# Transformer layer: gated-decay attention, then a SiLU-gated feed-forward block, in split fp32

A Trainium2 kernel in raw Bass, and a series of changes to it. Each change is traced through the code, then its result is given.

The kernel runs one layer with the operands of its main matmuls split into a float32r high half (Scalar engine copy) and a low half (Vector engine subtraction). In the feed-forward block each `Unit` takes seven products from four weight blocks, `B11`, `B12`, `B22` and `B21`, which sync loads into six 1024-column slots of `raw`. The Vector engine adds blocks in place four times per unit and counts these in `t_sum`. Part n of a group has its high half in `ring(0, n)` and its low half in `ring(1, n)`, two places each, counted by `t_hi` and `t_lo`; PE counts its reads in `highs_read` and `product`. Sync reloads a slot when a count shows that the slot's readers are done; the first group has two units and every later one four.

## The inputs

The reference program's inputs, by name, type and shape:

~~~text
x: float32 [1, 512, 2048]
norm_mix: float32 [1, 2048]
fox_w_in: float32 [1, 2048, 3076]
fox_b_f: float32 [1, 4]
fox_w_out: float32 [1, 1024, 2048]
sb_w_in: float32 [0, 2048, 3072]
sb_w_out: float32 [0, 1024, 2048]
diff_w_in: float32 [0, 2048, 3072]
diff_lambda_q1: float32 [0, 128]
diff_lambda_k1: float32 [0, 128]
diff_lambda_q2: float32 [0, 128]
diff_lambda_k2: float32 [0, 128]
diff_subln: float32 [0, 256]
diff_w_out: float32 [0, 1024, 2048]
norm_ffn: float32 [1, 2048]
ffn_w_gate_up: float32 [1, 2048, 11264]
ffn_w_down: float32 [1, 5632, 2048]
final_norm: float32 [2048]
~~~

## The kernel

This version passes the check below. Parts that the changes do not touch are left out, as marked.

~~~python
from contextlib import ExitStack
import concourse.bass as bass
from concourse import mybir
F32 = mybir.dt.float32
F32R = mybir.dt.float32r
ALU = mybir.AluOpType
ACT = mybir.ActivationFunctionType
AX = mybir.AxisListType.X
P = 128
SLAB = 2048
RAW = 3
RING = 2
BANK = 512
RMS_EPS = 1e-6
FLT_MAX = 3.4028234e38
QK, VV = 4, 2
PER_HEAD = QK + VV
PASSES = ((0, 0), (0, 1), (1, 0))
class At:
    def __init__(self, off, per=0, i=0):
        assert per % (RAW * RING) == 0
        self.off, self.per, self.i = off, per, i
        self.raw, self.ring = off % RAW, off % RING
    def count(self, more=0):
        return self.per * self.i + (self.off + more)
    def landed(self):
        return (16 * (self.per // RAW)) * self.i + 16 * (self.off // RAW + 1)
    def plus(self, j):
        return At(self.off + j, self.per, self.i)
HALF = 256
QK8 = 8
PART = 1024
G0_PARTS, G_PARTS = 26, 36
G0_PRODUCTS, G_PRODUCTS = 22, 32
G0_HIGHS, G_HIGHS = 18, 28
def counted(first, per, r, more):
    return more if r is None else per * r + (first + more)
class Unit:
    def __init__(self, r, u):
        self.r, self.u = r, u
        self.nth = u - 2 if r is None else u
        self.first = 4 + 7 * self.nth if r is None else 7 * u
    def part(self, e):
        return counted(G0_PARTS, G_PARTS, self.r, self.first + e + 1)
    def product(self, e):
        return counted(G0_PRODUCTS, G_PRODUCTS, self.r, self.first + e + 1)
    def sums(self, j):
        return counted(8, 16, self.r, 4 * self.nth + j)
    def combined(self, j):
        return counted(8, 16, self.r, 4 * self.nth + j)
    def copied(self, j):
        return counted(4, 8, self.r, 2 * self.nth + j)
    def silu(self, j):
        return 2 + 2 * self.nth + j if self.r is None else 8 * self.r + (6 + 2 * self.nth + j)
    def act(self):
        return counted(4, 4, self.r, self.u + 1)
LOADS_0 = {("B11", 2): (0, 1), ("B12", 2): (1, 1), ("B22", 2): (4, 2), ("B21", 2): (5, 2),
           ("B11", 3): (2, 2), ("B12", 3): (3, 2), ("B22", 3): (4, 3), ("B21", 3): (5, 3),
           ("gate", 0): (2, 1), ("gate", 1): (3, 1), ("up", 0): (4, 1), ("up", 1): (5, 1),
           ("down", 0): (1, 2), ("down", 1): (0, 2), ("down", 2): (4, 4), ("down", 3): (3, 3),
           ("down", 4): (5, 4), ("down", 5): (2, 3), ("down", 6): (4, 5), ("down", 7): (3, 4)}
LOADS = {("B11", 0): (0, 1), ("B12", 0): (1, 1), ("B22", 0): (4, 1), ("B21", 0): (5, 1),
         ("B11", 1): (2, 1), ("B12", 1): (3, 1), ("B22", 1): (4, 2), ("B21", 1): (5, 2),
         ("B11", 2): (0, 2), ("B12", 2): (1, 2), ("B22", 2): (4, 3), ("B21", 2): (5, 3),
         ("B11", 3): (2, 2), ("B12", 3): (3, 2), ("B22", 3): (4, 4), ("B21", 3): (5, 4),
         ("down", 0): (1, 3), ("down", 1): (0, 3), ("down", 2): (4, 5), ("down", 3): (3, 3),
         ("down", 4): (5, 5), ("down", 5): (2, 3), ("down", 6): (4, 6), ("down", 7): (3, 4)}
SLOT_LOADS_0 = (2, 2, 3, 4, 5, 4)
SLOT_LOADS = (3, 3, 3, 4, 6, 5)
def fox_layer(nc, x, norm_mix, w_in, b_f, w_out, norm_ffn, w_gu, w_down, norm_out, out):
    _, S, D = x.shape
    H = b_f.shape[1]
    A = w_out.shape[1]
    HD = A // H
    F = w_down.shape[1]
    NT, ND = S // P, D // P
    NH = HD // P
    NK = A // P
    NC = D // BANK
    OWN = (3, 2)
    G = 4
    GROUPS = F // P // G
    FFN = 3 * G
    SCALE = HD ** -0.5
    FIRST_WO = PER_HEAD * H
    FIRST_FFN = FIRST_WO + 2 * NC
    SLABS = FIRST_FFN + FFN * GROUPS
    TRI = NT * (NT + 1) // 2 * P
# ... lines 89 to 93 left out
    PT_BANKS = len(pt_cols)
# ... lines 95 to 100 left out
    with ExitStack() as ctx:
        def sb(name, shape, dt=F32):
            return ctx.enter_context(nc.sbuf_tensor(name, shape, dt))
        def sem(name):
            return ctx.enter_context(nc.semaphore(name))
        def f32(ap):
            return ap.bitcast(F32)
        with nc.sbuf_tensor("gain_out", [P, D], F32) as gain_out:
# ... lines 109 to 113 left out
        with ExitStack() as later:
            def over(name, cols, dt=F32):
                return later.enter_context(nc.sbuf_tensor(name, [P, cols], dt))
# ... lines 117 to 129 left out
        xres = xres_flat[:].rearrange("p (t d) -> p t d", d=D)
        qk = [[sb(f"{w}T_{n}", [P, NH, S], F32R) for n in ("hi", "lo")] for w in "qk"]
        v = [sb(f"v_{n}", [P, NT, HD], F32R) for n in ("hi", "lo")]
        pT = [sb(f"pT_{n}", [P, TRI], F32R) for n in ("hi", "lo")]
        vT = sb("vT", [P, NH, S])
        decay_h = sb("decay_h", [P, S], F32R)
        tmp = sb("tmp", [P, 4, BANK])
        decay_t = sb("decay_t", [P, S], F32R)
        decay_s = sb("decay_s", [P, S], F32R)
        bound = sb("bound", [P, P])
        wf = sb("wf", [P, ND, H])
        rows = sb("rows", [P, H, 4])
        row_of = sb("row_of", [P, 8])
        head_of = sb("head_of", [P, H])
        bf_all = sb("bf_all", [P, H])
        bf = sb("bf", [P, 1])
        negmax = sb("negmax", [P, NT])
        rowsum = sb("rowsum", [P, NT])
        rinv = sb("rinv", [P, NT])
        sb("mixer_rest", [P, 248])
        ident = sb("ident", [P, P])
        half = sb("half", [P, 1])
        sumsq = sb("sumsq", [P, NT, NC])
        pairs = sb("pairs", [P, 2])
        var = sb("var", [P, NT])
        rstd = sb("rstd", [P, NT])
        warm = f32(decay_s[:])
        ps = ctx.enter_context(nc.psum_tensor("ps", [P, 8, BANK], F32))
        PROJ = (0, 1)
        PVB = (2, 3)
        GATE = PVB[0]
        SC = (4, 5, 6, 7)
        YB = ((0, 1, 7, 4), (2, 3, 5, 6))
        GU = ((2, 3), (0, 1))
        def flat(t):
            return t[:, :, :].rearrange("p a b -> p (a b)")
        h_ffn = [flat(t).rearrange("p (h k t) -> p h k t", k=ND, t=HALF) for t in hT]
        def quarter(part, h, second):
            return flat(hT[part])[:, (2 * h + second) * SLAB:(2 * h + second + 1) * SLAB]
# ... lines 169 to 175 left out
        SEVEN = ((A11, 0), (S1, 1), (S2, 0), (S4, 2), (S3, 0), (A12, 3), (A22, 0))
        def bank_of(u, which):
            return (PROJ + PVB)[(u + which) % 4]
        def slot(n):
            return flat(raw)[:, n * PART:(n + 1) * PART]
        def ring(part, n):
            return split[part][:, 0, (n % 2) * PART:(n % 2 + 1) * PART]
        def parts(r, more):
            return counted(G0_PARTS, G_PARTS, r, more)
        def products_done(r, more):
            return counted(G0_PRODUCTS, G_PRODUCTS, r, more)
        def highs(r, more):
            return counted(G0_HIGHS, G_HIGHS, r, more)
        def y_before(r):
            return NT * NC if r is None else NT * NC * r + 2 * NT * NC
        def n_unit_parts(r):
            return G0_HIGHS if r is None else G_HIGHS
        def place(r, name, i):
            return (LOADS_0 if r is None else LOADS)[name, i]
        def wait_loaded(eng, r, name, i):
            n, nth_load = place(r, name, i)
            eng.wait_ge(part_in[n], 16 * nth_load if r is None else (16 * SLOT_LOADS[n]) * r
                        + 16 * (SLOT_LOADS_0[n] + nth_load))
        def units(r):
            return [Unit(r, u) for u in range(2 if r is None else 0, G)]
        x_in = [sem(f"x_in{i}") for i in range(NT)]
# ... lines 202 to 235 left out
        masked = sem("masked")
        max_ready = sem("max_ready")
        exp_done = sem("exp_done")
        inv_ready = sem("inv_ready")
        p_ready = sem("p_ready")
        vt_done = sem("vt_done")
        v_hi = sem("v_hi")
        v_ready = sem("v_ready")
        pt_done = sem("pt_done")
        pt_hi = sem("pt_hi")
        pt_ready = sem("pt_ready")
        pv_done = sem("pv_done")
        o_hi = sem("o_hi")
        o_ready = sem("o_ready")
        t_sum = sem("t_sum")
        t_hi = sem("t_hi")
        t_lo = sem("t_lo")
        highs_read = sem("highs_read")
        product = sem("product")
        s_sum = sem("s_sum")
        s_hi = sem("s_hi")
        s_lo = sem("s_lo")
        q_copied = sem("q_copied")
        combined = sem("combined")
        y_done = sem("y_done")
        added = sem("added")
        silu_done = sem("silu_done")
        a_done = sem("a_done")
        a_hi = sem("a_hi")
        a_ready = sem("a_ready")
        block = ctx.enter_context(nc.Block())
        def tmp_row(tb):
            return tmp[:, :, :].rearrange("p a b -> p (a b)")[:, p_at[tb]:p_at[tb] + (tb + 1) * P]
        def pad(part):
            return oT[0][:, part * 4:(part + 1) * 4, :].rearrange("p a b -> p (a b)").rearrange(
                "p (k n) -> p k n", n=P)
        def own_chunks(norm, tb, q):
            return NT * sum(OWN[:norm]) + OWN[norm] * tb + q + 1
        def shared_chunks(norm, tb, q):
            return NT * (norm * NC - sum(OWN[:norm])) + (NC - OWN[norm]) * tb + q - OWN[norm] + 1
        def wait_normalised(eng, norm, tb, q):
            if q < OWN[norm]:
                eng.wait_ge(h_ready, own_chunks(norm, tb, q))
            else:
                eng.wait_ge(h_pool, shared_chunks(norm, tb, q))
        DOWN = [(cb, tb) for cb in range(NC) for tb in range(NT)]
        LAST_DOWN = DOWN[:NT * (NC - 2)] + [(2, 0), (2, 1), (3, 0), (3, 1), (2, 2), (3, 2), (2, 3), (3, 3)]
        def nth(cb, tb, last=True):
            return (LAST_DOWN if last else DOWN).index((cb, tb)) + 1
        def down_bank(cb, tb, last):
            return (PROJ + PVB)[tb] if last and cb == NC - 1 else SC[tb]
# ... lines 287 to 292 left out
        def squared(cb, tb):
            return NT + NT * NC + nth(cb, tb)
        def weighed(cb, tb):
            return [at for at in LAST_DOWN if at[0] < NC - 1].index((cb, tb)) + 1
        def y(tb, cb):
            return xres[:, tb, cb * BANK:(cb + 1) * BANK]
        def turned(norm, tb, q):
            if norm == 0 and tb == 1:
                return (PROJ + PVB)[q], 0
            before = tb - 1 if norm or tb != 2 else 0
            return (YB[0] if norm else SC)[q], NT * NC * norm + NC * before + q + 1 if tb else 0
        def turned_to(part, norm, tb, q):
            if norm:
                return h_ffn[part][:, tb // 2, 4 * q:4 * q + 4, (tb % 2) * P:(tb % 2 + 1) * P]
            return hT[part][:, 4 * q:4 * q + 4, tb * P:(tb + 1) * P]
# ... lines 308 to 319 left out
        LAST_RAW, LAST_RING = (0, 2, 1, 0), (1, 0, 1, 0)
        LAST_LANDED = (16 * 13, 16 * 12, 16 * 12, 16 * 14)
        LAST = FIRST_FFN + 2
        def slab(halves, at, part, tile, cols):
            return halves[part][:, at.ring, tile * cols:(tile + 1) * cols]
        @block.sync
        def _(sp):
            def load(at, view, source, first=False):
                if not first:
                    sp.wait_ge(lo_ready, at.count(1 - RAW))
                sp.dma_start(view, source).then_inc(raw_in[at.raw], 16)
            def tile_of(at, cols):
                return raw[:, at.raw, :].rearrange("p (k n) -> p k n", n=cols)
# ... lines 333 to 357 left out
            def load_part(r, name, i):
                n, _ = place(r, name, i)
                if name == "down":
                    cb, second = divmod(i, 2)
                    k = 2 * second if r is None else G * r + (G + 2 * second)
                    source = w_down_v[:, bass.ds(k, 2), cb * BANK:(cb + 1) * BANK]
                    view = slot(n).rearrange("p (k n) -> p k n", n=BANK)
                else:
                    if r is None and name in ("gate", "up"):
                        up, second, u = name == "up", i, 1
                    else:
                        up, second, u = name in ("B12", "B22"), name in ("B21", "B22"), i
                    col = u * P + up * F if r is None else (G * P) * r + (G * P + u * P + up * F)
                    source = w_gu_v[:, QK8 * second:QK8 * second + QK8, bass.ds(col, P)]
                    view = slot(n).rearrange("p (k n) -> p k n", n=P)
                sp.dma_start(view, source).then_inc(part_in[n], 16)
            def load_units(r):
                every = units(r)
                if r is None:
                    sp.wait_ge(lo_ready, FIRST_FFN)
                    load_part(r, "gate", 0)
                    load_part(r, "gate", 1)
                    sp.wait_ge(lo_ready, FIRST_FFN + 1)
                    load_part(r, "up", 0)
                    load_part(r, "up", 1)
                    sp.wait_ge(lo_ready, FIRST_FFN + 2)
                    load_part(r, "B11", 2)
                    load_part(r, "B12", 2)
                    for n, (name, u) in enumerate((("B11", 3), ("B12", 3), ("B22", 2), ("B21", 2))):
                        sp.wait_ge(t_lo, n + 1)
                        load_part(r, name, u)
                else:
                    for n, name, u in ((1, "B12", 0), (2, "B11", 0), (5, "B21", 0), (6, "B11", 1), (7, "B22", 0),
                                       (8, "B12", 1)):
                        sp.wait_ge(t_lo, parts(r, n - 8))
                        load_part(r, name, u)
                for at in every[:-1]:
                    u, end = at.u, at.u == G - 2
                    sp.wait_ge(t_sum, at.sums(3))
                    load_part(r, "B22", u + 1)
                    if not (end and is_last(r)):
                        sp.wait_ge(t_lo, at.part(4))
                        load_part(r, *(("down", 0) if end else ("B12", u + 2)))
                    sp.wait_ge(t_sum, at.sums(4))
                    load_part(r, "B21", u + 1)
                    sp.wait_ge(t_lo, at.part(6))
                    if not (end and is_last(r)):
                        load_part(r, *(("down", 1) if end else ("B11", u + 2)))
            def is_last(r):
                return isinstance(r, int) and r == GROUPS - 2
            def load_group(r):
                load_units(r)
                at = units(r)[-1]
                sp.wait_ge(t_sum, at.sums(3))
                load_part(r, "down", 2)
                sp.wait_ge(t_lo, at.part(4))
                load_part(r, "down", 3)
                sp.wait_ge(t_sum, at.sums(4))
                load_part(r, "down", 4)
                sp.wait_ge(t_lo, at.part(6))
                load_part(r, "down", 5)
                for i in (6, 7):
                    sp.wait_ge(t_lo, parts(r, n_unit_parts(r) + i - 3))
                    load_part(r, "down", i)
            def load_last(cb):
                n = LAST_RAW[cb]
                sp.dma_start(raw[:, n, :].rearrange("p (k n) -> p k n", n=BANK),
                             w_down_v[:, (GROUPS - 1) * G:GROUPS * G, cb * BANK:(cb + 1) * BANK]
                             ).then_inc(raw_in[n], 16)
            load_group(None)
            with sp.Fori(0, GROUPS - 2) as r:
                load_group(r)
            load_units(GROUPS - 2)
            load_last(0)
            at = units(GROUPS - 2)[-1]
            sp.wait_ge(t_sum, at.sums(4))
            load_last(1)
            sp.wait_ge(t_lo, at.part(6))
            load_last(2)
            sp.wait_ge(lo_ready, LAST + 1)
            load_last(3)
            for tb in range(NT):
                for q, ready, count in ((1, out_act, 1), (3, out_dve, 1), (0, out_dve, 2), (2, out_act, 2)):
                    sp.wait_ge(ready, 2 * tb + count)
                    sp.dma_start(out_v[:, tb, q * BANK:(q + 1) * BANK], y(tb, q)).then_inc(out_done, 16)
            sp.wait_ge(out_done, 16 * NT * NC)
        @block.gpsimd
        def _(pool):
            nc.gpsimd.memset(warm, 0.0).then_inc(const_set, 1)
            nc.gpsimd.memset(half[:], -0.5).then_inc(const_set, 1)
            nc.gpsimd.memset(ident[:], 0.0).then_inc(const_set, 1)
            nc.gpsimd.memset(bound[:], FLT_MAX).then_inc(const_set, 1)
            nc.gpsimd.memset(rows[:], 0.0).then_inc(const_set, 1)
            pool.wait_ge(const_set, 5)
            nc.gpsimd.affine_select(out=ident[:], in_=ident[:], compare_op=ALU.not_equal, fill=1.0, base=0,
                                    pattern=[[-1, P]], channel_multiplier=1).then_inc(const_set, 1)
            for part in range(2):
                nc.gpsimd.memset(oT[0][:, part * 4:(part + 1) * 4, :].bitcast(F32), 0.0).then_inc(const_set, 1)
            nc.gpsimd.affine_select(out=bound[:], in_=bound[:], compare_op=ALU.is_ge, fill=-FLT_MAX, base=0,
                                    pattern=[[-1, P]], channel_multiplier=1).then_inc(const_set, 1)
            nc.gpsimd.affine_select(out=rows[:], in_=rows[:], compare_op=ALU.not_equal, fill=1.0, base=0,
                                    pattern=[[-32, H], [-1, 4]], channel_multiplier=1).then_inc(const_set, 1)
            steps = 0
            def step(ins):
                nonlocal steps
                steps += 1
                ins.then_inc(var_step, 1)
                pool.wait_ge(var_step, steps)
            for norm in range(2):
                for tb in range(NT):
                    v1 = var[:, tb:tb + 1]
                    if norm == 0:
                        pool.wait_ge(sq_done, tb + 1)
                        total = sumsq[:, tb, 0:1]
                    else:
                        pool.wait_ge(sq_done, NT + NT * NC * norm - NT + tb + 1)
                        step(nc.gpsimd.tensor_tensor(out=pairs[:], in0=sumsq[:, tb, 0:2], in1=sumsq[:, tb, 2:4],
                                                     op=ALU.add))
                        step(nc.gpsimd.tensor_tensor(out=v1, in0=pairs[:, 0:1], in1=pairs[:, 1:2], op=ALU.add))
                        total = v1
                    step(nc.gpsimd.tensor_scalar(v1, total, 1.0 / D, RMS_EPS, ALU.mult, ALU.add))
                    nc.gpsimd.tensor_tensor(out=rstd[:, tb:tb + 1], in0=v1, in1=half[:],
                                            op=ALU.pow).then_inc(rstd_ready, 1)
                    if tb == 0:
                        pool.wait_ge(gain_in, 16 * (norm + 1))
                    for q in range(OWN[norm], NC):
                        pool.wait_ge(scaled, shared_chunks(norm, tb, q))
                        nc.gpsimd.tensor_tensor(out=tmp[:, q, :], in0=tmp[:, q, :],
                                                in1=gain[:, q * BANK:(q + 1) * BANK],
                                                op=ALU.mult).then_inc(h_pool, 1)
            pool.wait_ge(gain_in, 16 * 3)
            for cb, tb in LAST_DOWN:
                v1 = var[:, tb:tb + 1]
                pool.wait_ge(sq_done, squared(cb, tb))
                if cb < NC - 1:
                    nc.gpsimd.tensor_tensor(out=y(tb, cb), in0=y(tb, cb), in1=gain_out[:, cb * BANK:(cb + 1) * BANK],
                                            op=ALU.mult).then_inc(weighted, 1)
                if cb == NC - 2:
                    step(nc.gpsimd.tensor_tensor(out=v1, in0=sumsq[:, tb, 0:1], in1=sumsq[:, tb, 1:2], op=ALU.add))
                    step(nc.gpsimd.tensor_tensor(out=v1, in0=v1, in1=sumsq[:, tb, 2:3], op=ALU.add))
                    step(nc.gpsimd.tensor_scalar(v1, v1, 1.0 / D, RMS_EPS, ALU.mult, ALU.add))
                if cb == NC - 1:
                    step(nc.gpsimd.tensor_scalar(v1, sumsq[:, tb, 3:4], 1.0 / D, v1, ALU.mult, ALU.add))
                    nc.gpsimd.tensor_tensor(out=rstd[:, tb:tb + 1], in0=v1, in1=half[:],
                                            op=ALU.pow).then_inc(rstd_ready, 1)
        CONSTS = 10
        @block.scalar
        def _(act):
            def split_hi(at, first=False):
                act.wait_ge(raw_in[at.raw], at.landed())
                if not first:
                    wait_used(act, at.plus(-RING))
                nc.scalar.activation(split[0][:, at.ring, :], raw[:, at.raw, :], ACT.Copy).then_inc(hi_ready, 1)
# ... lines 511 to 535 left out
            def take_pT(h):
                for b in range(PT_BANKS):
                    act.wait_ge(pt_done, PT_BANKS * h + (b + 1))
                    nc.scalar.activation(pT[0][:, b * BANK:b * BANK + pt_cols[b]], ps[:, SC[b], 0:pt_cols[b]],
                                         ACT.Copy).then_inc(pt_hi, 1)
            def take_o(h):
                for d in range(NH):
                    act.wait_ge(pv_done, NH * h + (d + 1))
                    nc.scalar.activation(oT[0][:, h * NH + d, :], ps[:, PVB[d], :], ACT.Copy).then_inc(o_hi, 1)
            def take_qk(h, at, j):
                wait_used(act, at.plus(j))
                nc.scalar.activation(qk[j // NH][0][:, j % NH, :], ps[:, PROJ[j % 2], :], ACT.Copy,
                                     scale=SCALE if j < NH else 1.0).then_inc(qk_hi, 1)
# ... lines 549 to 619 left out
            def square(count, cb, tb, scratch):
                act.wait_ge(added, count)
                nc.scalar.activation(scratch, y(tb, cb),
                                     ACT.Square, accum_out=sumsq[:, tb, cb:cb + 1]).then_inc(sq_done, 1)
# ... lines 624 to 636 left out
                    split_hi(wo.plus(2 * NC + 1))
                    scale(1, tb)
                if tb:
                    take_hT(1, tb - 1)
                if tb < NT - 1:
                    scale(1, tb)
            take_hT(1, NT - 1)
            def finish(tb):
                act.wait_ge(rstd_ready, NT * 2 + tb + 1)
                for cb in (1, 2):
                    act.wait_ge(weighted, weighed(cb, tb))
                    nc.scalar.activation(y(tb, cb), y(tb, cb), ACT.Copy,
                                         scale=rstd[:, tb:tb + 1]).then_inc(out_act, 1)
            def part_hi(r, n, source):
                if n >= 2:
                    if n - 2 < n_unit_parts(r):
                        act.wait_ge(highs_read, highs(r, n - 1))
                    elif n % 2 == 0:
                        act.wait_ge(product, products_done(r, n_unit_parts(r) + (n - n_unit_parts(r)) // 2))
                    else:
                        act.wait_ge(y_done, y_before(r) + NT * ((n - n_unit_parts(r)) // 2))
                elif r is None:
                    wait_used(act, At(FIRST_FFN))
                elif n == 0:
                    act.wait_ge(product, products_done(r, 0))
                else:
                    act.wait_ge(y_done, y_before(r))
                nc.scalar.activation(ring(0, n), source, ACT.Copy).then_inc(t_hi, 1)
            def plain_hi(r, n, name, i):
                wait_loaded(act, r, name, i)
                part_hi(r, n, slot(place(r, name, i)[0]))
            def sum_hi(at, e):
                act.wait_ge(t_sum, at.sums((0, 1, 2, 0, 3, 0, 4)[e]))
                part_hi(at.r, at.first + e, slot(place(at.r, "B12" if e == 4 else "B11", at.u)[0]))
            def down_hi(r, i):
                plain_hi(r, n_unit_parts(r) + i, "down", i)
            def copy_q(at, j):
                act.wait_ge(product, at.product(j))
                act.wait_ge(combined, at.combined(0))
                nc.scalar.activation(qq[:, j * HALF:(j + 1) * HALF], ps[:, bank_of(at.u, j), 0:HALF],
                                     ACT.Copy).then_inc(q_copied, 1)
            def gate_one(at):
                act.wait_ge(combined, at.combined(4))
                nc.scalar.activation(ga[:, 0:HALF], ga[:, 0:HALF], ACT.Silu).then_inc(silu_done, 1)
            def gate_two(at):
                act.wait_ge(product, at.product(6))
                nc.scalar.activation(ga[:, HALF:S], ps[:, bank_of(at.u, 0), 0:HALF], ACT.Silu).then_inc(silu_done, 1)
            def act_hi(r, f, source):
                act.wait_ge(a_done, counted(4, 4, r, f + 1))
                nc.scalar.activation(aT[0][:, f, :], source, ACT.Copy).then_inc(a_hi, 1)
            def unit(at, before, then):
# ... lines 688 to 691 left out
                if before:
                    act_hi(at.r, before.u, ga[:, :])
                plain_hi(at.r, at.first + 3, "B22", at.u)
                copy_q(at, 1)
                sum_hi(at, 4)
# ... lines 697 to 709 left out
            def is_last(r):
                return isinstance(r, int) and r == GROUPS - 2
            def all_units(r):
                every = units(r)
                for at, before, then in zip(every, [None] + every[:-1], every[1:] + [None]):
                    unit(at, before, then)
# ... lines 716 to 742 left out
            def fourth_piece(i):
                act.wait_ge(s_sum, 24 + 3 * i + 3)
                if i == 0:
                    wait_used(act, At(FIRST_FFN + 1))
                nc.scalar.activation(S4[0][:, i * S:(i + 1) * S], qq[:], ACT.Copy).then_inc(s_hi, 1)
# ... lines 748 to 785 left out
        def _(dve):
            def split_lo(at):
                dve.wait_ge(hi_ready, at.count(1))
                nc.vector.tensor_tensor(split[1][:, at.ring, :], raw[:, at.raw, :],
                                        f32(split[0][:, at.ring, :]), ALU.subtract).then_inc(lo_ready, 1)
# ... lines 791 to 834 left out
            def take_o(h):
                for d in range(NH):
                    dve.wait_ge(o_hi, NH * h + (d + 1))
                    nc.vector.tensor_tensor(oT[1][:, h * NH + d, :], ps[:, PVB[d], :],
                                            f32(oT[0][:, h * NH + d, :]), ALU.subtract).then_inc(o_ready, 1)
            def take_qk(h, j):
                dve.wait_ge(qk_hi, QK * h + (j + 1))
                hi, lo = (part[:, j % NH, :] for part in qk[j // NH])
                nc.vector.scalar_tensor_tensor(lo, ps[:, PROJ[j % 2], :], SCALE if j < NH else 1.0, f32(hi),
                                               ALU.mult, ALU.subtract).then_inc(qk_done, 1)
# ... lines 845 to 883 left out
            nc.vector.tensor_scalar(row_of[:, 6:8], row_of[:, 2:4], -1.0, None, ALU.mult).then_inc(stat, 1)
            nc.vector.tensor_tensor(row_of[:, 4:5], row_of[:, 0:1], row_of[:, 1:2], ALU.add).then_inc(stat, 1)
            nc.vector.tensor_tensor(row_of[:, 5:6], row_of[:, 2:3], row_of[:, 3:4], ALU.add).then_inc(stat, 1)
            z, soft, logs, cum, mixed = tmp[:, 0, :], tmp[:, 3, :], tmp[:, 1, :], tmp[:, 2, :], tmp[:, 3, :]
            dve.wait_ge(bf_in, 16)
# ... lines 889 to 892 left out
            dve.wait_ge(f_done, 1)
            nc.vector.tensor_scalar(z, ps[:, GATE, :], bf[:, 0:1], None, ALU.add).then_inc(gate_v, 1)
            dve.wait_ge(gate_s, 3)
            nc.vector.scalar_tensor_tensor(logs, z, 0.0, soft, ALU.min, ALU.subtract).then_inc(gate_v, 1)
            dve.wait_ge(gate_v, 2)
            nc.vector.memset(z, 1.0).then_inc(gate_v, 1)
            dve.wait_ge(gate_v, 3)
            nc.vector.tensor_tensor_scan(cum, z, logs, 0.0, ALU.mult, ALU.add).then_inc(gate_v, 1)
            dve.wait_ge(gate_v, 4)
            nc.vector.tensor_copy(decay_h[:], cum).then_inc(gate_v, 1)
# ... lines 903 to 905 left out
            nc.vector.tensor_scalar(mixed, f32(decay_h[:]), row_of[:, 0:1], row_of[:, 5:6], ALU.mult,
                                    ALU.add).then_inc(gate_v, 1)
            nc.vector.tensor_scalar(z, f32(decay_h[:]), row_of[:, 6:7], row_of[:, 4:5], ALU.mult,
                                    ALU.add).then_inc(gate_v, 1)
            dve.wait_ge(gate_v, 8)
            nc.vector.scalar_tensor_tensor(decay_t[:], logs, row_of[:, 1:2], mixed, ALU.mult,
                                           ALU.add).then_inc(gate_v, 1)
            nc.vector.scalar_tensor_tensor(decay_s[:], logs, row_of[:, 7:8], z, ALU.mult,
                                           ALU.add).then_inc(gate_v, 1)
            dve.wait_ge(gate_v, 10)
            head(At(0, PER_HEAD, 0), 0, head_of[:, 0:1])
# ... lines 917 to 923 left out
            take_o(H - 1)
            def add(count, cb, bank, tb):
                dve.wait_ge(y_done, count)
                part = y(tb, cb)
                nc.vector.tensor_tensor(part, ps[:, bank, :], part, ALU.add).then_inc(added, 1)
            split_lo(wo.plus(2))
            for cb in range(NC - 1):
# ... lines 931 to 959 left out
            def part_lo(r, n, source):
                dve.wait_ge(t_hi, parts(r, n + 1))
                if n >= 2:
                    if n - 2 < n_unit_parts(r):
# ... lines 964 to 972 left out
                else:
                    dve.wait_ge(y_done, y_before(r))
                nc.vector.tensor_tensor(ring(1, n), source, f32(ring(0, n)), ALU.subtract).then_inc(t_lo, 1)
            def named_lo(r, n, name, i):
                part_lo(r, n, slot(place(r, name, i)[0]))
            def unit_lo(at, e):
                named_lo(at.r, at.first + e, ("B11", "B11", "B11", "B22", "B12", "B21", "B11")[e], at.u)
            def down_lo(r, i):
                named_lo(r, n_unit_parts(r) + i, "down", i)
            def sum_of(at, into, other):
                x1, x2 = (slot(place(at.r, name, at.u)[0]) for name in (into, other))
                nc.vector.tensor_tensor(x1, x1, x2, ALU.add).then_inc(t_sum, 1)
            def first_sum(at):
                dve.wait_ge(t_lo, at.part(0))
                wait_loaded(dve, at.r, "B12", at.u)
                sum_of(at, "B11", "B12")
            def second_sum(at):
                dve.wait_ge(t_lo, at.part(1))
                wait_loaded(dve, at.r, "B22", at.u)
                sum_of(at, "B11", "B22")
            def combine(at, out, j, in0, in1, op):
                nc.vector.tensor_tensor(out, in0, in1, op).then_inc(combined, 1)
            def bank(at, which):
                return ps[:, bank_of(at.u, which), 0:HALF]
            def act_out(r, f, count):
                dve.wait_ge(silu_done, count)
                nc.vector.tensor_tensor(ga[:], ga[:], cc[:], ALU.mult).then_inc(a_done, 1)
            def act_lo(r, f, source):
                dve.wait_ge(a_hi, counted(4, 4, r, f + 1))
                nc.vector.tensor_tensor(aT[1][:, f, :], source, f32(aT[0][:, f, :]),
                                        ALU.subtract).then_inc(a_ready, 1)
            def unit(at, before, then):
                unit_lo(at, 1)
                second_sum(at)
                if before:
                    act_out(at.r, before.u, before.silu(2))
                unit_lo(at, 2)
                if before:
                    act_lo(at.r, before.u, ga[:])
                elif at.r is None:
                    act_lo(None, 0, ga[:])
                    act_lo(None, 1, cc[:])
                    dve.wait_ge(a_ready, 2)
                unit_lo(at, 3)
                dve.wait_ge(t_sum, at.sums(2))
                sum_of(at, "B12", "B22")
                dve.wait_ge(q_copied, at.copied(2))
                dve.wait_ge(product, at.product(2))
                dve.wait_ge(a_done, counted(4, 4, at.r, at.u))
                nc.vector.tensor_tensor(cc[:, 0:HALF], qq[:, HALF:2 * HALF], bank(at, 0),
                                        ALU.subtract).then_inc(combined, 1)
                unit_lo(at, 4)
                dve.wait_ge(product, at.product(3))
                dve.wait_ge(combined, at.combined(1))
                nc.vector.tensor_tensor(cc[:, 0:HALF], bank(at, 2), cc[:, 0:HALF], ALU.add).then_inc(combined, 1)
                unit_lo(at, 5)
                dve.wait_ge(t_lo, at.part(2))
                sum_of(at, "B11", "B21")
                dve.wait_ge(product, at.product(4))
                nc.vector.tensor_tensor(cc[:, HALF:S], qq[:, HALF:2 * HALF], bank(at, 0),
                                        ALU.subtract).then_inc(combined, 1)
                unit_lo(at, 6)
                dve.wait_ge(product, at.product(5))
                dve.wait_ge(a_ready, counted(4, 4, at.r, at.u))
                nc.vector.tensor_tensor(ga[:, 0:HALF], bank(at, 3), qq[:, 0:HALF], ALU.add).then_inc(combined, 1)
                if then:
                    unit_lo(then, 0)
                    first_sum(then)
                elif is_last(at.r):
                    last_lo(0)
                else:
                    down_lo(at.r, 0)
            def is_last(r):
                return isinstance(r, int) and r == GROUPS - 2
            def all_units(r):
                every = units(r)
                for at, before, then in zip(every, [None] + every[:-1], every[1:] + [None]):
                    unit(at, before, then)
            def group(r, following):
                all_units(r)
                at = units(r)[-1]
                down_lo(r, 1)
                act_out(r, at.u, at.silu(2))
# ... lines 1056 to 1066 left out
            def last_lo(cb):
                dve.wait_ge(hi_ready, LAST + cb + 1)
                nc.vector.tensor_tensor(split[1][:, LAST_RING[cb], :], raw[:, LAST_RAW[cb], :],
                                        f32(split[0][:, LAST_RING[cb], :]), ALU.subtract).then_inc(lo_ready, 1)
            def step(out, in0, in1, op):
                nc.vector.tensor_tensor(out, in0, in1, op).then_inc(s_sum, 1)
            def low(out, source, hi, count):
                dve.wait_ge(s_hi, count)
                nc.vector.tensor_tensor(out, source, hi, ALU.subtract).then_inc(s_lo, 1)
# ... lines 1076 to 1093 left out
            def third_low(i):
                c = slice(i * S, (i + 1) * S)
                low(S3[1][:, c], qq[:], f32(S3[0][:, c]), 3 * i + 3)
# ... lines 1097 to 1140 left out
        def _(pe):
# ... lines 1142 to 1158 left out
            ALL = slice(0, S)
            EARLY, LATE = slice(0, S // 2), slice(S // 2, S)
            def project(at, bank, tokens=ALL, tiles=range(ND)):
                pe.wait_ge(lo_ready, at.count(1))
                return products(ps[:, bank, tokens], lambda part, k: slab(split, at, part, k, P),
                                lambda part, k: hT[part][:, k, tokens], tiles, first=tiles[0] == 0,
                                last=tiles[-1] == ND - 1)
# ... lines 1166 to 1220 left out
            def stay_warm(n):
                for _ in range(n):
                    ins = nc.tensor.matmul(ps[:, PROJ[0], :], warm[:, 0:P], warm, start=True, stop=True)
                ins.then_inc(warmed, 1)
            padded = [pad(0), pad(1)]
            def gate(tokens, tiles):
                return products(ps[:, GATE, tokens], lambda part, k: padded[part][:, k, :],
                                lambda part, k: hT[part][:, k, tokens], tiles, first=tiles[0] == 0,
                                last=tiles[-1] == ND - 1)
# ... lines 1230 to 1253 left out
            def mix(cb, tb, tiles, first=False, last=False):
                at = wo.plus(2 * cb)
                return products(ps[:, YB[cb % 2][tb], :], lambda part, k: oT[part][:, k, tb * P:(tb + 1) * P],
                                lambda part, k: slab(split, at.plus(k // 4), part, k % 4, BANK),
                                tiles, first=first, last=last)
# ... lines 1259 to 1273 left out
            for tb in range(NT):
                ins = mix(0, tb, late, last=True)
                ins.then_inc(y_done, 1)
            def half(cb, part, tb):
                pe.wait_ge(lo_ready, wo.plus(2 * cb + part).count(1))
                if part == 0 and cb >= 2:
# ... lines 1280 to 1296 left out
            def early(at, bank, h, tiles=range(ND)):
                pe.wait_ge(lo_ready, at.count(1))
                return products(ps[:, bank, h * HALF:(h + 1) * HALF], lambda part, k: slab(split, at, part, k, P),
                                lambda part, k: h_ffn[part][:, h, k, :], tiles, first=tiles[0] == 0,
                                last=tiles[-1] == ND - 1)
            def plain_part(n, bank, second):
# ... lines 1303 to 1308 left out
                ins.then_inc(highs_read, 1)
                pe.wait_ge(t_lo, n + 1)
                for k in range(QK8):
                    ins = nc.tensor.matmul(out, ring(1, n)[:, k * P:(k + 1) * P], h_ffn[0][:, :, QK8 * second + k, :],
                                           start=False, stop=second == 1 and k == QK8 - 1)
                ins.then_inc(product, 1)
            def half_product(at, e):
# ... lines 1316 to 1326 left out
                ins.then_inc(highs_read, 1)
                pe.wait_ge(t_lo, at.part(e))
                for k in range(QK8):
                    ins = nc.tensor.matmul(out, ring(1, n)[:, k * P:(k + 1) * P],
# ... lines 1331 to 1363 left out
            def bank_free(r, cb, tb, last=False):
                before = nth(cb - 1, tb, last) if cb else nth(NC - 1, tb, last=False) - NT * NC
                pe.wait_ge(added, y_before(r) + before)
# ... lines 1367 to 1371 left out
            def group(r):
                for at in units(r):
                    unit(at)
                for cb in range(NC):
                    for second in range(2):
                        pe.wait_ge(t_lo, parts(r, n_unit_parts(r) + 2 * cb + second + 1))
                        if cb == 0:
                            pe.wait_ge(a_ready, counted(4, 4, r, 2 * second + 2))
                        for tb in range(NT):
                            if second == 0:
# ... lines 1382 to 1404 left out
            def last_down(cb, tb, tiles, start=True, stop=True):
                return products(ps[:, down_bank(cb, tb, True), :],
                                lambda part, k: aT[part][:, k, tb * P:(tb + 1) * P],
                                lambda part, k: split[part][:, LAST_RING[cb], k * BANK:(k + 1) * BANK],
                                tiles, first=start, last=stop)
            pe.wait_ge(a_ready, counted(4, 4, r, G - 1))
            pe.wait_ge(lo_ready, LAST + 1)
            for tb in range(2):
                bank_free(r, 0, tb)
                last_down(0, tb, range(G - 1), stop=False)
            pe.wait_ge(a_ready, counted(4, 4, r, G))
            for tb in range(2):
                last_down(0, tb, [G - 1], start=False).then_inc(y_done, 1)
# ... lines 1418 to 1422 left out
_INS = ["x", "norm_mix", "fox_w_in", "fox_b_f", "fox_w_out", "norm_ffn", "ffn_w_gate_up", "ffn_w_down", "final_norm"]
def kernel(**inputs):
# ... lines 1425 to 1430 left out
    for name in _INS:
        a = _np.ascontiguousarray(inputs[name])
        arrays[f"in_{name}_dram"] = a
        args.append(nc.dram_tensor(f"in_{name}_dram", a.shape, _mybir.dt.from_np(a.dtype), kind="ExternalInput").ap())
    shape = tuple(inputs["x"].shape)
    args.append(nc.dram_tensor("out_0_dram", shape, _mybir.dt.float32, kind="ExternalOutput").ap())
# ... lines 1437 to 1440 left out
~~~

## The check

Each version is built for the chip and then run in the instruction-level simulator with its race detector on. The run must end, and the outputs must be finite and agree with the reference within bounds. A version can fail by a data race (a PSUM bank conflict among them), a semaphore race, a deadlock, NaN or inf, wrong values, a read of memory that it has not written, or a refusal by the build. The simulator fills memory that was never written with NaN and refuses most reads of bytes that still belong to an earlier tile.

## Change 1, to the kernel above

~~~diff
--- before.py
+++ after.py
@@ -45,7 +45,9 @@
     def product(self, e):
         return counted(G0_PRODUCTS, G_PRODUCTS, self.r, self.first + e + 1)
     def sums(self, j):
-        return counted(8, 16, self.r, 4 * self.nth + j)
+        return counted(4, 8, self.r, 2 * self.nth + j)
+    def summed(self):
+        return 16 * (self.nth + 1) if self.r is None else 64 * self.r + 16 * (2 + self.nth + 1)
     def combined(self, j):
         return counted(8, 16, self.r, 4 * self.nth + j)
     def copied(self, j):
@@ -149,6 +151,7 @@
         sb("mixer_rest", [P, 248])
         ident = sb("ident", [P, P])
         half = sb("half", [P, 1])
+        turn_of = sb("turn_of", [P, 1])
         sumsq = sb("sumsq", [P, NT, NC])
         pairs = sb("pairs", [P, 2])
         var = sb("var", [P, NT])
@@ -248,6 +251,8 @@
         o_hi = sem("o_hi")
         o_ready = sem("o_ready")
         t_sum = sem("t_sum")
+        sum_in = [sem(f"sum{j}_in") for j in (3, 4)]
+        turns = sem("turns")
         t_hi = sem("t_hi")
         t_lo = sem("t_lo")
         highs_read = sem("highs_read")
@@ -393,7 +398,7 @@
                         load_part(r, name, u)
                 for at in every[:-1]:
                     u, end = at.u, at.u == G - 2
-                    sp.wait_ge(t_sum, at.sums(3))
+                    sp.wait_ge(t_lo, at.part(4))
                     load_part(r, "B22", u + 1)
                     if not (end and is_last(r)):
                         sp.wait_ge(t_lo, at.part(4))
@@ -408,11 +413,11 @@
             def load_group(r):
                 load_units(r)
                 at = units(r)[-1]
-                sp.wait_ge(t_sum, at.sums(3))
+                sp.wait_ge(t_lo, at.part(4))
                 load_part(r, "down", 2)
                 sp.wait_ge(t_lo, at.part(4))
                 load_part(r, "down", 3)
-                sp.wait_ge(t_sum, at.sums(4))
+                sp.wait_ge(t_lo, at.part(6))
                 load_part(r, "down", 4)
                 sp.wait_ge(t_lo, at.part(6))
                 load_part(r, "down", 5)
@@ -430,7 +435,7 @@
             load_units(GROUPS - 2)
             load_last(0)
             at = units(GROUPS - 2)[-1]
-            sp.wait_ge(t_sum, at.sums(4))
+            sp.wait_ge(t_lo, at.part(6))
             load_last(1)
             sp.wait_ge(t_lo, at.part(6))
             load_last(2)
@@ -485,6 +490,25 @@
                         nc.gpsimd.tensor_tensor(out=tmp[:, q, :], in0=tmp[:, q, :],
                                                 in1=gain[:, q * BANK:(q + 1) * BANK],
                                                 op=ALU.mult).then_inc(h_pool, 1)
+            def add_part(at, j, into, other):
+                x1, x2 = (slot(place(at.r, name, at.u)[0]) for name in (into, other))
+                if at.r is not None or at.nth or j:
+                    pool.wait_ge(turns, counted(4, 8, at.r, 2 * at.nth + j))
+                nc.gpsimd.tensor_tensor(out=turn_of[:], in0=half[:], in1=half[:], op=ALU.add).then_inc(turns, 1)
+                pool.dma_start(x1, x2, accum_op=ALU.add).then_inc(sum_in[j], 16)
+            def unit_sums(at):
+                pool.wait_ge(t_sum, at.sums(2))
+                add_part(at, 0, "B12", "B22")
+                pool.wait_ge(t_lo, at.part(2))
+                wait_loaded(pool, at.r, "B21", at.u)
+                add_part(at, 1, "B11", "B21")
+            for at in units(None):
+                unit_sums(at)
+            with pool.Fori(0, GROUPS - 2) as r:
+                for at in units(r):
+                    unit_sums(at)
+            for at in units(GROUPS - 2):
+                unit_sums(at)
             pool.wait_ge(gain_in, 16 * 3)
             for cb, tb in LAST_DOWN:
                 v1 = var[:, tb:tb + 1]
@@ -649,6 +673,7 @@
                                          scale=rstd[:, tb:tb + 1]).then_inc(out_act, 1)
             def part_hi(r, n, source):
                 if n >= 2:
+                    act.wait_ge(t_lo, parts(r, n - 1))
                     if n - 2 < n_unit_parts(r):
                         act.wait_ge(highs_read, highs(r, n - 1))
                     elif n % 2 == 0:
@@ -666,7 +691,10 @@
                 wait_loaded(act, r, name, i)
                 part_hi(r, n, slot(place(r, name, i)[0]))
             def sum_hi(at, e):
-                act.wait_ge(t_sum, at.sums((0, 1, 2, 0, 3, 0, 4)[e]))
+                if e < 4:
+                    act.wait_ge(t_sum, at.sums(e))
+                else:
+                    act.wait_ge(sum_in[e // 2 - 2], at.summed())
                 part_hi(at.r, at.first + e, slot(place(at.r, "B12" if e == 4 else "B11", at.u)[0]))
             def down_hi(r, i):
                 plain_hi(r, n_unit_parts(r) + i, "down", i)
@@ -1014,8 +1042,6 @@
                     act_lo(None, 1, cc[:])
                     dve.wait_ge(a_ready, 2)
                 unit_lo(at, 3)
-                dve.wait_ge(t_sum, at.sums(2))
-                sum_of(at, "B12", "B22")
                 dve.wait_ge(q_copied, at.copied(2))
                 dve.wait_ge(product, at.product(2))
                 dve.wait_ge(a_done, counted(4, 4, at.r, at.u))
@@ -1026,8 +1052,6 @@
                 dve.wait_ge(combined, at.combined(1))
                 nc.vector.tensor_tensor(cc[:, 0:HALF], bank(at, 2), cc[:, 0:HALF], ALU.add).then_inc(combined, 1)
                 unit_lo(at, 5)
-                dve.wait_ge(t_lo, at.part(2))
-                sum_of(at, "B11", "B21")
                 dve.wait_ge(product, at.product(4))
                 nc.vector.tensor_tensor(cc[:, HALF:S], qq[:, HALF:2 * HALF], bank(at, 0),
                                         ALU.subtract).then_inc(combined, 1)
~~~

The third and fourth operand sums of each unit move from the Vector engine to accumulating DMAs on the GpSimd queue, with `sum_in` and re-based `t_sum` counts ordering them. Two things are to be checked: whether every remaining `at.sums` wait names a `t_sum` count that is reached in time, and whether `part_hi` rewrites `ring(0, n)` only after `part_lo` has read the earlier part.

After the diff `sum_of` is called by `first_sum` and `second_sum`, so a unit adds 2 to `t_sum`: 4 in the first group, 8 in each later one, as in `counted(4, 8, self.r, 2 * self.nth + j)`. `sum_hi` for e below 4 and `unit_sums` name these counts. Sync still waits for `at.sums(4)` before loading `B21`. That is 2*nth+4, the next unit's `sums(2)`, and `every[:-1]` guarantees a next unit. Its `second_sum` needs its `B11` and `B12`, issued a pass or a prelude earlier, and its `B22`, issued above this wait; `B21` enters behind part 2, which follows `second_sum`. The count is reached.

Part n writes the place of `ring(0, n)` that part n-2 used. The subtraction of part n-2 reads that place and brings `t_lo` to n-1 within the group, the count in `act.wait_ge(t_lo, parts(r, n - 1))`. That subtraction waits for `t_hi` of its own part, issued two parts before, so the wait orders the rewrite without a circle. Parts 4 and 6 also wait for `at.summed()`, 16 per unit on each `sum_in`, so the `t_lo` counts `at.part(4)` and `at.part(6)` that sync waits for follow the two DMAs; the next unit's `second_sum`, behind `at.sums(4)`, follows part 6 on the Vector queue.

Verdict: it passes the check.

Result: the version passed the check.

## Change 2, to the kernel above

~~~diff
--- before.py
+++ after.py
@@ -248,6 +248,7 @@
         o_hi = sem("o_hi")
         o_ready = sem("o_ready")
         t_sum = sem("t_sum")
+        sum_in = sem("sum_in")
         t_hi = sem("t_hi")
         t_lo = sem("t_lo")
         highs_read = sem("highs_read")
@@ -393,12 +394,12 @@
                         load_part(r, name, u)
                 for at in every[:-1]:
                     u, end = at.u, at.u == G - 2
-                    sp.wait_ge(t_sum, at.sums(3))
+                    sp.wait_ge(t_lo, at.part(4))
                     load_part(r, "B22", u + 1)
                     if not (end and is_last(r)):
                         sp.wait_ge(t_lo, at.part(4))
                         load_part(r, *(("down", 0) if end else ("B12", u + 2)))
-                    sp.wait_ge(t_sum, at.sums(4))
+                    sp.wait_ge(t_lo, at.part(6))
                     load_part(r, "B21", u + 1)
                     sp.wait_ge(t_lo, at.part(6))
                     if not (end and is_last(r)):
~~~

The loads of `B22` and `B21` for the next unit in `load_units` now wait on `t_lo` instead of `t_sum`, and an unused semaphore `sum_in` is added. Two things are to be checked: whether every reader of the `B22` slot has finished once `t_lo` reaches `at.part(4)`, and whether `t_lo` can reach `at.part(6)` without any load that sync issues after that wait.

Slot 4 holds `B22`. Its readers are `second_sum`, the high copy and the low subtraction of part 3, and the third add, `sum_of(at, "B12", "B22")`. `sum_hi(at, 4)` waits for `t_sum` at 4*nth+3 in the first group, so the second and third adds are complete before part 4 raises `t_hi`. `part_lo` of part 4 waits for that `t_hi`, and its own increment brings `t_lo` to `at.part(4)`. The same count contains part 3's subtraction, which had waited for part 3's copy. All four readers are done.

Part 6 needs the unit's own `B11`, `B12`, `B22` and `B21`. These were issued in an earlier pass of the loop or before it: the six-entry list names all four for unit 0, and the first group issues them for unit 2. Behind the new wait stand `B21` of unit u+1, first used at that unit's part 5, and `B11` of u+2 or `"down", 1`. The Vector engine issues `unit_lo(at, 6)` before `unit_lo(then, 0)`, so `at.part(6)` arrives. It also follows `sums(4)`, the last add from `B21`.

Verdict: it passes the check.

Result: the version passed the check.

## Change 3, to the kernel above

~~~diff
--- before.py
+++ after.py
@@ -248,6 +248,8 @@
         o_hi = sem("o_hi")
         o_ready = sem("o_ready")
         t_sum = sem("t_sum")
+        sum_in = [sem(f"sum{j}_in") for j in (3, 4)]
+        turns = sem("turns")
         t_hi = sem("t_hi")
         t_lo = sem("t_lo")
         highs_read = sem("highs_read")
@@ -393,7 +395,7 @@
                         load_part(r, name, u)
                 for at in every[:-1]:
                     u, end = at.u, at.u == G - 2
-                    sp.wait_ge(t_sum, at.sums(3))
+                    sp.wait_ge(t_lo, at.part(4))
                     load_part(r, "B22", u + 1)
                     if not (end and is_last(r)):
                         sp.wait_ge(t_lo, at.part(4))
~~~

In `load_units` the load of the next unit's `B22` waits for `t_lo` at `at.part(4)` instead of a `t_sum` count, and semaphores `sum_in` and `turns` are declared. Two things are to be checked: whether `sum_of` and the plain part have finished reading the `B22` slot by then, and whether `t_lo` reaches `at.part(4)` without a load queued behind that wait.

In the first group unit 2 has `nth` 0 and `first` 4, so `at.part(4)` is 9 and `at.sums(3)` is 3. `sum_hi(at, 4)` waits for `t_sum` at 3, which the third add, `sum_of(at, "B12", "B22")`, produces after `second_sum` made 2. Then the copy raises `t_hi` to 9, `part_lo` waits for that, and `t_lo` becomes 9. Both adds that read slot 4 therefore precede the count. Part 3 is the eighth of the nine subtractions, and it waited for the copy of `B22` through `t_hi`. Later groups shift all these counts by whole groups and units alike. The slot has no reader left.

Parts 0 to 4 take `B11`, `B12` and `B22` of the same unit, all issued in an earlier pass or in the prelude. The load held by the wait is `B22` of unit u+1, whose first reader is the next unit's `second_sum`, behind that unit's part 1. Sync's next `sp.wait_ge(t_lo, at.part(4))` names the same count, so nothing that part 4 needs is held back.

Verdict: it passes the check.

Result: the version passed the check.

## Change 4, on top of change 3

~~~diff
--- before.py
+++ after.py
@@ -45,7 +45,9 @@
     def product(self, e):
         return counted(G0_PRODUCTS, G_PRODUCTS, self.r, self.first + e + 1)
     def sums(self, j):
-        return counted(8, 16, self.r, 4 * self.nth + j)
+        return counted(4, 8, self.r, 2 * self.nth + j)
+    def summed(self):
+        return 16 * (self.nth + 1) if self.r is None else 64 * self.r + 16 * (2 + self.nth + 1)
     def combined(self, j):
         return counted(8, 16, self.r, 4 * self.nth + j)
     def copied(self, j):
@@ -149,6 +151,7 @@
         sb("mixer_rest", [P, 248])
         ident = sb("ident", [P, P])
         half = sb("half", [P, 1])
+        turn_of = sb("turn_of", [P, 1])
         sumsq = sb("sumsq", [P, NT, NC])
         pairs = sb("pairs", [P, 2])
         var = sb("var", [P, NT])
~~~

`Unit.sums` now counts two sums per unit instead of four, a method `summed` is added, and a one-column buffer `turn_of` is allocated after `half`. Two things are to be checked: whether the added `turn_of` leaves the SBUF layout and its overlays valid, and whether each count from `at.sums` matches the `t_sum` increments that `first_sum`, `second_sum` and `sum_of` make.

`turn_of` is a [P, 1] fp32 buffer, 4 bytes per partition, entered by its own `sb` call behind `mixer_rest`, `ident` and `half`. Buffers allocated in front of it keep their places and `sumsq` gets its own range behind it, so the layout stays valid.

A unit still makes four `t_sum` increments here: `first_sum`, `second_sum` and the two `sum_of` calls in `unit`. Unit 2 makes 1 to 4, and unit 3's `first_sum` makes 5. Unit 3 has `nth` 1, so `at.sums(1)` is now 2*1+1 = 3, a count unit 2's third add reaches. Its part 1 is n = 4+7+1 = 12. `sum_hi` may then copy slot 2, unit 3's `B11`, once `highs_read` is 11. `first_sum` rewrites slot 2 after `t_lo` reaches 12, which follows the copy of part 11 and not of part 12. Read and in-place write of slot 2 are unordered: a data race.

In `load_group`, `at.sums(3)` for unit 3 is 5 instead of 7, a second fault; count 5 comes from that very `first_sum`, so it is met later.

Verdict: it fails with a data race.

Result: the version failed with a data race.

~~~text
RaceCondition: Single-core race (core 0)
WRITE(raw) without proper synchronization with prior op READ(raw) which is Activation instruction #214, but this WRITE is only synchronized with Activation instructions through #212.
Prior Instruction I-1064 : ACT Activation wait:S[highs_read]>=11 out=[dt.float32r@split_hi_set:[[4096, 128], [1, 1024]]] in=[dt.float32@raw_set+2048:[[6144, 128], [1, 1024]], 0, 1, 0] func=ActivationFunctionType.Copy  update:S[t_hi]++1
Current Instruction I-2272 : DVE TensorTensor wait:S[part_in3]>=32 out=[dt.float32@raw_set+2048:[[6144, 128], [1, 1024]]] in=[dt.float32@raw_set+2048:[[6144, 128], [1, 1024]], dt.float32@raw_set+3072:[[6144, 128], [1, 1024]]] op=AluOpType.add  update:S[t_sum]++1
~~~

## Change 5, on top of change 1

~~~diff
--- before.py
+++ after.py
@@ -403,7 +403,7 @@
                     if not (end and is_last(r)):
                         sp.wait_ge(t_lo, at.part(4))
                         load_part(r, *(("down", 0) if end else ("B12", u + 2)))
-                    sp.wait_ge(t_sum, at.sums(4))
+                    sp.wait_ge(t_lo, at.part(6))
                     load_part(r, "B21", u + 1)
                     sp.wait_ge(t_lo, at.part(6))
                     if not (end and is_last(r)):
~~~

In `load_units` the load of the next unit's `B21` now waits for `t_lo` at `at.part(6)` instead of `t_sum` at `at.sums(4)`. Two things are to be checked: whether the accumulating DMA and the plain part have finished reading the `B21` slot at that count, and whether `t_lo` can reach `at.part(6)` without a load that sync issues later.

Slot 5 holds `B21`. Part 5 reads it on the Scalar and Vector engines, and `add_part(at, 1, "B11", "B21")` reads it as the source of a DMA that adds 16 to `sum_in[1]`. `sum_hi(at, 6)` waits for `sum_in[6 // 2 - 2]`, which is that semaphore, at 16 for unit 2 of the first group, 32 for unit 3 and 64r + 16*(3+nth) later. The next unit's DMA waits for that unit's `part(2)`, behind part 6, so two never share the count. The Trainium skill's page "DMA: Bandwidth & Descriptors" says that only the full 16 means all data landed. The copy of part 6, its subtraction and then `t_lo` follow. The count also contains part 5's subtraction, which waited for its copy, so every reader is done.

Part 6 needs the four blocks of its own unit, issued in an earlier pass or prelude; `wait_loaded(pool, at.r, "B21", at.u)` names that unit too. The load held is `B21` of unit u+1, first used behind that unit's part 2, n = first+9, against first+6 for part 6. The count arrives.

Verdict: it passes the check.

Result: the version passed the check.

## Change 6, to the kernel above

~~~diff
--- before.py
+++ after.py
@@ -412,7 +412,7 @@
                 load_part(r, "down", 2)
                 sp.wait_ge(t_lo, at.part(4))
                 load_part(r, "down", 3)
-                sp.wait_ge(t_sum, at.sums(4))
+                sp.wait_ge(t_lo, at.part(6))
                 load_part(r, "down", 4)
                 sp.wait_ge(t_lo, at.part(6))
                 load_part(r, "down", 5)
@@ -430,7 +430,7 @@
             load_units(GROUPS - 2)
             load_last(0)
             at = units(GROUPS - 2)[-1]
-            sp.wait_ge(t_sum, at.sums(4))
+            sp.wait_ge(t_lo, at.part(6))
             load_last(1)
             sp.wait_ge(t_lo, at.part(6))
             load_last(2)
~~~

The loads of `"down", 4` in `load_group` and of `load_last(1)` now wait for `t_lo` at `at.part(6)` instead of `t_sum` at `at.sums(4)`. Two things are to be checked: whether both halves of `raw` that `load_last(1)` overwrites have been read at that count, and whether `t_lo` reaches `at.part(6)` without any load queued behind either wait.

`LAST_RAW[1]` is 2, so `load_last(1)` writes `raw[:, 2, :]`, columns 4096 to 6143, which are slots 4 and 5 with `B22` and `B21` of unit 3. Slot 4 is read by the second and third adds and by part 3; slot 5 by the fourth add and by part 5. `sum_hi(at, 6)` waits for `t_sum` at `at.sums(4)`, the count of all four adds. Its copy raises `t_hi`, part 6's subtraction waits for that, and `t_lo` then stands at `at.part(6)`. This count contains the subtractions of parts 3 and 5, each behind its own copy. Both halves are free, and so is slot 5 for `"down", 4`.

Unit 3's four blocks are issued inside `load_units`, before either wait: `B22` and `B21` in the pass of unit 2, `B12` and `B11` in that of unit 1 or in the first group's prelude. In a later group part 6 is n = 27 and the down parts begin at 28. In the last group `last_lo(0)` follows `unit_lo(at, 6)`. Part 6 uses neither held load, so the count is reached.

Verdict: it passes the check.

Result: the version passed the check.

## Change 7, on top of change 5

~~~diff
--- before.py
+++ after.py
@@ -673,7 +673,6 @@
                                          scale=rstd[:, tb:tb + 1]).then_inc(out_act, 1)
             def part_hi(r, n, source):
                 if n >= 2:
-                    act.wait_ge(t_lo, parts(r, n - 1))
                     if n - 2 < n_unit_parts(r):
                         act.wait_ge(highs_read, highs(r, n - 1))
                     elif n % 2 == 0:
@@ -695,6 +694,7 @@
                     act.wait_ge(t_sum, at.sums(e))
                 else:
                     act.wait_ge(sum_in[e // 2 - 2], at.summed())
+                    act.wait_ge(t_lo, at.part(e - 2))
                 part_hi(at.r, at.first + e, slot(place(at.r, "B12" if e == 4 else "B11", at.u)[0]))
             def down_hi(r, i):
                 plain_hi(r, n_unit_parts(r) + i, "down", i)
~~~

The `t_lo` wait at the head of `part_hi` is removed, and `sum_hi` instead waits for `t_lo` at `at.part(e - 2)` for the two sums made by DMA. Two things are to be checked: whether these waits cover parts 4 and 6 in `ring(0, n)`, and whether each part issued through `plain_hi` rewrites `ring(0, n)` only after `part_lo` has read the part two before.

Part 4 rewrites the place in `ring(0, n)` that part 2 used, and part 6 the place of part 4. `sum_hi` now waits for `at.part(2)` and `at.part(4)` on `t_lo`, the counts which the subtractions of parts 2 and 4 make. Those two rewrites are ordered.

Part 5, the `B21` block, takes its source through `plain_hi` and rewrites the place of part 3. In the first group's unit 2, `first` is 4, so these are n = 9 and n = 7, both at columns 1024 to 2047 of the high half. `part_hi` for n = 9 waits for `highs_read` at 8. PE raises that after reading part 7's highs and only then waits for part 7's low, so it proves lows 0 to 6. `sum_hi(at, 4)` before it proved `t_lo` at 7, again lows 0 to 6, and the DMA behind `sum_in[0]` was issued on `at.sums(2)`, earlier still. `unit_lo(at, 3)` makes count 8 and may still be subtracting `ring(0, 7)` from `B22` while the copy of `B21` overwrites it. On the chip the low half could come out wrong as well: a data race.

Verdict: it fails with a data race.

Result: the version failed with a data race.

~~~text
RaceCondition: Single-core race (core 0)
WRITE(split_hi) without proper synchronization with prior op READ(split_hi) which is DVE instruction #301, but this WRITE is only synchronized with DVE instructions through #298.
Prior Instruction I-2407 : DVE TensorTensor wait:S[product]>=6 out=[dt.float32r@split_lo_set+1024:[[4096, 128], [1, 1024]]] in=[dt.float32@raw_set+4096:[[6144, 128], [1, 1024]], dt.float32@split_hi_set+1024:[[4096, 128], [1, 1024]]] op=AluOpType.subtract  update:S[t_lo]++1
Current Instruction I-1178 : ACT Activation wait:S[highs_read]>=8 out=[dt.float32r@split_hi_set+1024:[[4096, 128], [1, 1024]]] in=[dt.float32@raw_set+5120:[[6144, 128], [1, 1024]], 0, 1, 0] func=ActivationFunctionType.Copy  update:S[t_hi]++1
~~~

## Change 8, on top of change 6

~~~diff
--- before.py
+++ after.py
@@ -408,7 +408,7 @@
             def load_group(r):
                 load_units(r)
                 at = units(r)[-1]
-                sp.wait_ge(t_sum, at.sums(3))
+                sp.wait_ge(t_lo, at.part(4))
                 load_part(r, "down", 2)
                 sp.wait_ge(t_lo, at.part(4))
                 load_part(r, "down", 3)
@@ -430,7 +430,7 @@
             load_units(GROUPS - 2)
             load_last(0)
             at = units(GROUPS - 2)[-1]
-            sp.wait_ge(t_lo, at.part(6))
+            sp.wait_ge(t_sum, at.sums(4))
             load_last(1)
             sp.wait_ge(t_lo, at.part(6))
             load_last(2)
~~~

The load of `"down", 2` in `load_group` now waits for `t_lo` at `at.part(4)`, and the wait before `load_last(1)` goes back to `t_sum` at `at.sums(4)`. Two things are to be checked: whether `t_sum` at `at.sums(4)` frees both slots of `raw` that `load_last(1)` overwrites, and whether the `B22` slot has no reader left when `t_lo` reaches `at.part(4)`.

Here a unit makes four `t_sum` increments. For unit 3 of the last group, `at.sums(4)` is 16r + 8 + 12 + 4 = 16r+24, which equals all increments, 8 + 16*(r+1). The last one is `sum_of(at, "B11", "B21")`. `load_last(1)` writes `raw[:, 2, :]`, slots 4 and 5. That add reads slot 5, and in front of it on the Vector queue stand `unit_lo(at, 5)` on slot 5 and `second_sum`, `unit_lo(at, 3)` and the third add on slot 4. The Trainium skill's page "PSUM — Partial Sum Buffer" calls this queue strict FIFO. The Scalar copies of parts 3 and 5 precede their subtractions through `t_hi`. Both slots are free at that count.

`"down", 2` goes to slot 4. `sum_hi(at, 4)` waits for `at.sums(3)`, the third add and last summing reader of `B22`; its copy raises `t_hi`, and part 4's subtraction brings `t_lo` to `at.part(4)`, one above part 3's. No reader of `B22` remains. Part 4 needs `B11`, `B12` and `B22` of unit 3, which `load_units` issued before, so the wait ends.

Verdict: it passes the check.

Result: the version passed the check.
